# Two-layer AdaLN trunk: pooling, stick-breaking attention, gated short convolution, final RMSNorm

A Trainium2 kernel in Tile, and a series of changes to it. Each change is traced through the code, then its result is given.

The activations stay transposed in SBUF as eight `x` tiles of 128 channels by 512 tokens, and each layer builds a normalised `hh`/`hl` pair of F32R tiles from them. Every weight block for TensorE is a unit (the AdaLN weights go through `ada_load` to VectorE): `load_upto` brings it into a `raw` tile, `split_upto` splits it into a rounded hi and a remainder lo, and `next_unit` hands the pair to groups of three matmuls (`mm3`, `mm3v`, or written out in `start`) that accumulate in PSUM banks of pools `pm` and `pz`. Layer 0 interleaves the pooling groups, the stick-breaking attention heads and the gates in the order of `self.seq`; layer 1 runs sixteen gated convolution tiles with an output projection after each eight. TensorE and the SP queue follow program order through `tc.manual_schedule(engines={PE, SP})`, while the other engines are scheduled by readiness outside `start`, apart from instructions marked with `keep_in_program_order`. Semaphores for data dependencies and slot reuse are generated from the tile accesses, and slots of one tag go to its tiles in the order of their first writes.

## The reference

~~~python
import jax, jax.numpy as jnp
from jax import lax
import numpy as np
D_MODEL = 1024
BATCH = 1
SEQ = 512
DEPTH = 2
EXPAND = 2
D_INNER = EXPAND * D_MODEL
D_POOL = D_INNER // 2
D_SB = D_INNER - D_POOL
POOL_WINDOWS = (2, 4, 8, 16)
N_POOL_GROUPS = len(POOL_WINDOWS)
POOL_GROUP = D_POOL // N_POOL_GROUPS
SB_HEAD_DIM = 64
SB_HEADS = D_SB // SB_HEAD_DIM
SB_BLOCK = 128
CONV_WIDTH = 3
D_CONV = D_INNER
D_IN_EVEN = D_POOL + 3 * D_SB + D_INNER
D_IN_ODD = 3 * D_CONV + D_INNER
N_EVEN = (DEPTH + 1) // 2
N_ODD = DEPTH // 2
EPS = 1e-6
kernel_name = "hybrid_pool_stickbreak_shortconv_adaln"
def rmsnorm(x, g):
    xf = x.astype(jnp.float32)
    y = xf * lax.rsqrt(jnp.mean(xf * xf, axis=-1, keepdims=True) + EPS)
    return (y * g.astype(jnp.float32)).astype(x.dtype)
def adaln_params(c, w, b):
    m = jax.nn.silu(c) @ w + b
    shift, scale, gate = jnp.split(m, 3, axis=-1)
    return shift[:, None, :], scale[:, None, :], gate[:, None, :]
def pool_mixer(u, w_grp, scale):
    bsz, s, _ = u.shape
    uf = u.astype(jnp.float32)
    cs = jnp.cumsum(uf, axis=1)
    pos = jnp.arange(s, dtype=jnp.float32)
    outs = []
    for gi, w in enumerate(POOL_WINDOWS):
        sl = slice(gi * POOL_GROUP, (gi + 1) * POOL_GROUP)
        cg = cs[..., sl]
        prev = jnp.pad(cg, ((0, 0), (w, 0), (0, 0)))[:, :s]
        count = jnp.minimum(pos + 1.0, float(w))[None, :, None]
        outs.append((cg - prev) / count - uf[..., sl])
    p = jnp.stack(outs, axis=2).astype(u.dtype)
    y = jnp.einsum('bsgc,gcd->bsgd', p, w_grp).reshape(bsz, s, D_POOL)
    return y * scale
def stick_breaking_attention(q, k, v):
    bsz, s, _, _ = q.shape
    qh, kh, vh = (jnp.swapaxes(t, 1, 2) for t in (q, k, v))
    inv_sqrt = 1.0 / np.sqrt(SB_HEAD_DIM).astype(np.float32)
    outs = []
    for blk in range(s // SB_BLOCK):
        q0 = blk * SB_BLOCK
        end = q0 + SB_BLOCK
        qb = qh[:, :, q0:end]
        kb = kh[:, :, :end]
        vb = vh[:, :, :end]
        z = jnp.einsum('bhqd,bhkd->bhqk', qb, kb).astype(jnp.float32) * inv_sqrt
        q_pos = jnp.arange(q0, end)[:, None]
        k_pos = jnp.arange(end)[None, :]
        causal = k_pos < q_pos
        log_fail = jnp.where(causal, -jax.nn.softplus(z), 0.0)
        after = lax.cumsum(log_fail, axis=3, reverse=True) - log_fail
        a = jnp.where(causal, jnp.exp(jax.nn.log_sigmoid(z) + after), 0.0)
        outs.append(jnp.einsum('bhqk,bhkd->bhqd', a.astype(vb.dtype), vb))
    o = jnp.concatenate(outs, axis=2)
    return jnp.swapaxes(o, 1, 2).reshape(bsz, s, SB_HEADS * SB_HEAD_DIM)
def even_mixer(h, w_in, pool_w, pool_scale, w_out):
    bsz, s, _ = h.shape
    proj = h @ w_in
    u_pool, q, k, v, gate = jnp.split(
        proj, [D_POOL, D_POOL + D_SB, D_POOL + 2 * D_SB, D_POOL + 3 * D_SB], axis=-1)
    y_pool = pool_mixer(u_pool, pool_w, pool_scale)
    shp = (bsz, s, SB_HEADS, SB_HEAD_DIM)
    y_sb = stick_breaking_attention(q.reshape(shp), k.reshape(shp), v.reshape(shp))
    y = jnp.concatenate([y_pool, y_sb], axis=-1) * jax.nn.silu(gate)
    return y @ w_out
def odd_mixer(h, w_in, conv_w, conv_b, w_out):
    s = h.shape[1]
    proj = h @ w_in
    gb, gc, u, gate = jnp.split(proj, [D_CONV, 2 * D_CONV, 3 * D_CONV], axis=-1)
    u = gc * u
    up = jnp.pad(u, ((0, 0), (CONV_WIDTH - 1, 0), (0, 0)))
    conv = conv_b + sum(up[:, j:j + s] * conv_w[j] for j in range(CONV_WIDTH))
    y = gb * conv * jax.nn.silu(gate)
    return y @ w_out
def setup_inputs(seed: int = 0) -> dict:
    key = jax.random.key(seed)
    ks = jax.random.split(key, 16)
    f32 = jnp.float32
    D = D_MODEL
    nrm = lambda k, shp, sc: jax.random.normal(k, shp, f32) * sc
    return {
        "x": nrm(ks[0], (BATCH, SEQ, D), 1.0),
        "c": nrm(ks[1], (BATCH, D), 1.0),
        "norm_g": 1.0 + nrm(ks[2], (DEPTH, D), 0.02),
        "ada_w": nrm(ks[3], (DEPTH, D, 3 * D), 0.1 * D ** -0.5),
        "ada_b": nrm(ks[4], (DEPTH, 3 * D), 0.01),
        "even_w_in": nrm(ks[5], (N_EVEN, D, D_IN_EVEN), D ** -0.5),
        "pool_w": nrm(ks[6], (N_EVEN, N_POOL_GROUPS, POOL_GROUP, POOL_GROUP), POOL_GROUP ** -0.5),
        "pool_scale": 1.0 + nrm(ks[7], (N_EVEN, D_POOL), 0.02),
        "even_w_out": nrm(ks[8], (N_EVEN, D_INNER, D), D_INNER ** -0.5),
        "odd_w_in": nrm(ks[9], (N_ODD, D, D_IN_ODD), D ** -0.5),
        "conv_w": nrm(ks[10], (N_ODD, CONV_WIDTH, D_CONV), CONV_WIDTH ** -0.5),
        "conv_b": nrm(ks[11], (N_ODD, D_CONV), 0.01),
        "odd_w_out": nrm(ks[12], (N_ODD, D_INNER, D), D_INNER ** -0.5),
        "final_g": 1.0 + nrm(ks[13], (D,), 0.02),
    }
def reference(x, c, norm_g, ada_w, ada_b, even_w_in, pool_w, pool_scale, even_w_out,
              odd_w_in, conv_w, conv_b, odd_w_out, final_g):
    for i in range(DEPTH):
        shift, scale, gate = adaln_params(c, ada_w[i], ada_b[i])
        h = rmsnorm(x, norm_g[i]) * (1.0 + scale) + shift
        j = i // 2
        if i % 2 == 0:
            y = even_mixer(h, even_w_in[j], pool_w[j], pool_scale[j], even_w_out[j])
        else:
            y = odd_mixer(h, odd_w_in[j], conv_w[j], conv_b[j], odd_w_out[j])
        x = x + ((1.0 + gate) * y).astype(x.dtype)
    return rmsnorm(x, final_g)
_drawn_inputs = setup_inputs
def setup_inputs(seed=0):
    import zlib
    import numpy as np
    out = dict(_drawn_inputs(seed))
    spreads = {}
    factors = {'ada_b': 2.971, 'pool_scale': 19.607, 'conv_b': 25.831, 'final_g': 7.533}
    for name, (base, spread) in spreads.items():
        noise = np.random.default_rng([zlib.crc32(name.encode()), seed]).standard_normal(out[name].shape)
        drawn = base * np.exp(spread * noise) if base else spread * noise
        out[name] = __import__('jax').numpy.asarray(drawn.astype(out[name].dtype))
    for name, factor in factors.items():
        out[name] = (out[name] * factor).astype(out[name].dtype)
    return out
~~~

## The kernel

This version passes the check below.

~~~python
from contextlib import ExitStack
import concourse.bass as bass
import concourse.tile as tile
from concourse import mybir
from concourse.masks import make_identity
F32 = mybir.dt.float32
F32R = mybir.dt.float32r
AF = mybir.ActivationFunctionType
ALU = mybir.AluOpType
PSUM = bass.MemoryType.PSUM
PE = mybir.EngineType.PE
ACT = mybir.EngineType.Activation
DVE = mybir.EngineType.DVE
POOL = mybir.EngineType.Pool
SP = mybir.EngineType.SP
P = 128
S = 512
D = 1024
KT = D // P
EPS = 1e-6
WINDOWS = (2, 4, 8, 16)
PAD = 16
C_G = 0
C_B = 16
C_PS = 64
C_CW = 72
C_CB = 120
C_FG = 136
C_INV = 144
N_CST = 160
class Trunk:
    def __init__(self, ctx, tc, io):
        self.tc, self.nc, self.io = tc, tc.nc, io
        pool = lambda name, bufs, **kw: ctx.enter_context(tc.tile_pool(name=name, bufs=bufs, **kw))
        self.c1 = pool("c1", 1)
        self.wp = pool("wp", 2)
        self.yp = pool("yp", 9)
        self.ap = pool("ap", 1)
        self.tp = pool("tp", 2)
        self.pm = pool("pm", 3, space=PSUM)
        self.pz = pool("pz", 5, space=PSUM)
        self.units = []
        self.loaded = 0
        self.split_done = 0
        self.used = 0
    def t512(self, tag, n=S, bufs=2):
        return self.tp.tile([P, n], F32, tag=tag, name=tag, bufs=bufs)
    def hilo(self, hi, lo, src, eng=None, ordered=False):
        a = self.nc.scalar.copy(out=hi, in_=src)
        b = (eng or self.nc.vector).tensor_tensor(out=lo, in0=src, in1=hi.bitcast(F32), op=ALU.subtract)
        if ordered:
            self.tc.keep_in_program_order(a)
            self.tc.keep_in_program_order(b)
    def add_unit(self, src, cols=1024, lo_eng=None):
        self.units.append(dict(src=src, cols=cols, lo_eng=lo_eng, dst=None))
        return len(self.units) - 1
    def load_upto(self, n):
        while self.loaded < min(n, len(self.units)):
            u = self.units[self.loaded]
            u["raw"] = self.wp.tile([P, 1024], F32, tag="raw", name="raw", bufs=3)
            self.nc.sync.dma_start(u["raw"][:, : u["cols"]], u["src"])
            self.loaded += 1
    def split_upto(self, n, ordered=False):
        while self.split_done < min(n, len(self.units)):
            self.load_upto(self.split_done + 1)
            u = self.units[self.split_done]
            c = u["cols"]
            if u["dst"] is None:
                hi = self.wp.tile([P, 1024], F32R, tag="whi", name="whi", bufs=3)
                lo = self.wp.tile([P, 1024], F32R, tag="wlo", name="wlo", bufs=3)
            else:
                hi, lo = u["dst"]
            self.hilo(hi[:, :c], lo[:, :c], u["raw"][:, :c], u["lo_eng"], ordered)
            u["w"] = (hi, lo)
            self.split_done += 1
    def next_unit(self, ahead=2):
        i = self.used
        self.split_upto(i + 1)
        self.load_upto(i + 3)
        self.split_upto(i + 1 + ahead)
        self.load_upto(i + 4)
        self.used += 1
        return self.units[i]["w"]
    def ada_load(self, layer, part, kt, early=None):
        if early is not None:
            raw = early[:, (2 * kt + part) % 4]
        else:
            raw = self.wp.tile([P, 1024], F32, tag="araw", name="araw", bufs=3)
        self.nc.sync.dma_start(raw, self.io["ada"][layer, part * KT + kt])
        return raw
    def ada_dot(self, layer, part, kt, raw, ordered=False):
        nc = self.nc
        col = self.adacol(layer, part, kt)
        b = C_B + layer * 24 + part * KT + kt
        ins = nc.vector.tensor_tensor_reduce(
            raw, raw, self.cbc, 1.0, self.cst[:, b : b + 1], ALU.mult, ALU.add, col
        )
        if ordered:
            self.tc.keep_in_program_order(ins)
        if part == 1:
            nc.vector.scalar_tensor_tensor(
                col, col, 1.0, self.cst[:, C_G + layer * 8 + kt : C_G + layer * 8 + kt + 1], ALU.add, ALU.mult
            )
        elif part == 2:
            nc.vector.tensor_scalar_add(col, col, 1.0)
    def ada_next(self, n):
        for _ in range(min(n, len(self.ada_rest))):
            a = self.ada_rest.pop(0)
            self.ada_dot(*a, self.ada_load(*a), True)
    def adacol(self, layer, part, kt):
        i = layer * 24 + part * KT + kt
        return self.ada[:, i : i + 1]
    def square(self, kt, sl, out=None):
        sq = self.t512("t") if out is None else out
        n = sl.stop - sl.start
        self.nc.scalar.activation(sq[:, :n], self.x[kt][:, sl], AF.Square)
        return sq
    def colsum(self, ps, t, first, last):
        self.nc.tensor.matmul(ps, self.ones, t, start=first, stop=last)
    def rstd(self, ps, rs, sl):
        nc = self.nc
        n = sl.stop - sl.start
        y = rs[:, sl]
        nc.scalar.activation(y, ps, AF.Abs_reciprocal_sqrt, bias=self.eps, scale=1.0 / D)
        v = self.t512("sgp")[:, :n]
        r = self.t512("sgp")[:, :n]
        nc.scalar.activation(r, y, AF.Square)
        if n == S:
            nc.scalar.activation(v, ps, AF.Identity, bias=self.heps, scale=-0.5 / D)
        else:
            nc.vector.tensor_scalar(v, ps, -0.5 / D, -0.5 * EPS, ALU.mult, ALU.add)
        nc.vector.tensor_tensor(out=r, in0=r, in1=v, op=ALU.mult)
        nc.vector.scalar_tensor_tensor(y, r, 1.5, y, ALU.add, ALU.mult)
        return y
    def warm(self, n):
        ps = self.zbank()
        for _ in range(n):
            self.nc.tensor.matmul(ps, self.zero[:, :P], self.zero, start=True, stop=True)
    def preload_rsqrt(self, after):
        n = after.shape[0]
        self.nc.scalar.activation(self.junk[:n], after, AF.Abs_reciprocal_sqrt, bias=self.eps[:n], scale=0.0)
    def h_scale(self, layer, kt, rstd, sl):
        t = self.t512("t")[:, : sl.stop - sl.start]
        self.nc.vector.scalar_tensor_tensor(
            t, self.x[kt][:, sl], self.adacol(layer, 1, kt), rstd, ALU.mult, ALU.mult
        )
        return t
    def h_hi(self, layer, kt, t, sl):
        self.nc.scalar.activation(self.hh[kt][:, sl], t, AF.Identity, bias=self.adacol(layer, 0, kt))
    def h_lo(self, layer, kt, t, sl):
        self.nc.vector.scalar_tensor_tensor(
            self.hl[kt][:, sl], t, self.adacol(layer, 0, kt), self.hh[kt][:, sl].bitcast(F32), ALU.add, ALU.subtract
        )
    def make_h(self, layer, kt, rstd, sl):
        t = self.h_scale(layer, kt, rstd, sl)
        self.h_hi(layer, kt, t, sl)
        self.h_lo(layer, kt, t, sl)
    def mm3(self, ps, wh, wl, xh, xl, first, last):
        mm = self.nc.tensor.matmul
        mm(ps, wh, xh, start=first, stop=False)
        mm(ps, wh, xl, start=False, stop=False)
        mm(ps, wl, xh, start=False, stop=last)
    def mtile(self):
        wh, wl = self.next_unit()
        ps = self.pm.tile([P, S], F32, tag="m", name="m")
        for k in range(KT):
            c = slice(k * P, (k + 1) * P)
            self.mm3(ps, wh[:, c], wl[:, c], self.hh[k], self.hl[k], k == 0, k == KT - 1)
        return ps
    def ytile(self):
        return (
            self.yp.tile([P, S], F32R, tag="yh", name="yh"),
            self.yp.tile([P, S], F32R, tag="yl", name="yl"),
        )
    def silu_ps(self, ps, tag):
        sg = self.t512(tag)
        self.nc.scalar.activation(sg, ps, AF.Sigmoid)
        self.nc.vector.tensor_tensor(out=sg, in0=sg, in1=ps, op=ALU.mult)
        return sg
    def out_mm(self, ps, w, ys, ks, sl=slice(0, S), n=8):
        wh, wl = w
        for k in ks:
            c = slice(k * P, (k + 1) * P)
            yh, yl = ys[k]
            self.mm3(ps[:, sl], wh[:, c], wl[:, c], yh[:, sl], yl[:, sl], k == 0, k == n - 1)
    def x_add(self, layer, mt, ps, sl=slice(0, S)):
        x = self.x[mt][:, sl]
        self.nc.vector.scalar_tensor_tensor(x, ps[:, sl], self.adacol(layer, 2, mt), x, ALU.mult, ALU.add)
    def mbank(self):
        return self.pm.tile([P, S], F32, tag="m", name="m")
    def zbank(self):
        return self.pz.tile([P, S], F32, tag="z", name="zb")
    def outproj(self, layer, ys, hook=None):
        for mt in range(8):
            w = self.next_unit()
            ps = self.mbank()
            self.out_mm(ps, w, ys, range(8))
            self.x_add(layer, mt, ps)
            if hook:
                hook(mt)
    def outproj_norm(self, layer, ys, late=None):
        acc = []
        full, ha, hb = slice(0, S), slice(0, 256), slice(256, S)
        def post(mt, ps):
            self.x_add(layer, mt, ps)
            if mt == 0:
                acc.append(self.square(mt, full, self.t512("yt", bufs=1)))
            else:
                sq = self.square(mt, full)
                self.nc.vector.tensor_tensor(out=acc[0], in0=acc[0], in1=sq, op=ALU.add)
        first = 0
        if late:
            w0, w1 = self.next_unit(), self.next_unit(1)
            p0, p1 = self.mbank(), self.mbank()
            early = (0, 1, 4, 5, 6)
            self.out_mm(p0, w0, ys, early)
            late()
            self.out_mm(p1, w1, ys, early)
            for ks in ((2, 3), (7,)):
                self.out_mm(p0, w0, ys, ks)
                self.out_mm(p1, w1, ys, ks)
            post(0, p0)
            post(1, p1)
            first = 2
        for mt in range(first, 6):
            w = self.next_unit()
            ps = self.mbank()
            self.out_mm(ps, w, ys, range(8))
            post(mt, ps)
        w6, w7 = self.next_unit(), self.next_unit(4)
        p6, p7 = self.mbank(), self.mbank()
        rs = self.t512("u", S + PAD, 1)
        acc = acc[0]
        def post6(sl):
            self.x_add(layer, 6, p6, sl)
            sq = self.square(6, sl, self.t512("u0", S + PAD, 1))[:, :256]
            self.nc.vector.tensor_tensor(out=acc[:, sl], in0=acc[:, sl], in1=sq, op=ALU.add)
        def post7(sl):
            self.x_add(layer, 7, p7, sl)
            return self.square(7, sl, self.t512("u1", S + PAD, 1))[:, :256]
        def stats(sl, sq):
            ps = self.zbank()[:, :256]
            self.colsum(ps, acc[:, sl], True, False)
            self.colsum(ps, sq, False, True)
            return self.rstd(ps, rs, sl)
        self.out_mm(p6, w6, ys, range(8), ha)
        post6(ha)
        self.out_mm(p7, w7, ys, range(8), ha)
        sq = post7(ha)
        self.out_mm(p6, w6, ys, range(5), hb)
        ra = stats(ha, sq)
        self.out_mm(p6, w6, ys, range(5, 8), hb)
        post6(hb)
        self.out_mm(p7, w7, ys, range(8), hb)
        sq = post7(hb)
        return ra, lambda: stats(hb, sq)
    def qk_post(self, ps, which):
        nc = self.nc
        lo_half, hi_half = slice(0, 64), slice(64, 128)
        ap = self.ap
        if which == "q":
            qe = ap.tile([P, S], F32R, tag="qe", name="qe")
            qo = ap.tile([P, S], F32R, tag="qo", name="qo")
            nc.scalar.copy(out=qe[lo_half], in_=ps[lo_half])
            nc.scalar.copy(out=qo[hi_half], in_=ps[hi_half])
            nc.vector.tensor_tensor(out=qe[hi_half], in0=ps[lo_half], in1=qe[lo_half].bitcast(F32), op=ALU.subtract)
            nc.vector.tensor_tensor(out=qo[lo_half], in0=ps[hi_half], in1=qo[hi_half].bitcast(F32), op=ALU.subtract)
            self.q = (qe, qo)
        else:
            ks = []
            for own, oth, s in ((lo_half, hi_half, "e"), (hi_half, lo_half, "o")):
                kh = ap.tile([P, S], F32R, tag="kh" + s, name="kh" + s)
                kl = self.kl[s]
                nc.scalar.copy(out=kh[own], in_=ps[own])
                nc.scalar.copy(out=kh[oth], in_=ps[own])
                nc.vector.tensor_tensor(out=kl[own], in0=ps[own], in1=kh[own].bitcast(F32), op=ALU.subtract)
                ks.append((kh, kl))
            self.k = ks
    ZOFF = {3: 0, 2: 512, 0: 896, 1: 1024}
    TOFF = {0: 0, 1: 512, 3: 896, 2: 1024}
    def attn_z(self, par):
        nc = self.nc
        q = self.q[par]
        kh, kl = self.k[par]
        sw = self.ap.tile([P, 1280], F32, tag="s", name="s", bufs=2)
        fw = self.ap.tile([P, 1280], F32, tag="f", name="f", bufs=2)
        for blocks in ((3,), (2, 0), (1,)):
            ps = self.pz.tile([P, S], F32, tag="z", name="z")
            o0 = self.ZOFF[blocks[0]]
            for i in blocks:
                n = (i + 1) * P
                o = self.ZOFF[i] - o0
                qs = q[:, i * P : (i + 1) * P]
                nc.tensor.matmul(ps[:, o : o + n], qs, kh[:, :n], start=True, stop=False)
                nc.tensor.matmul(ps[:, o : o + n], qs, kl[:, :n], start=False, stop=True)
            w = sum((i + 1) * P for i in blocks)
            nc.scalar.activation(fw[:, o0 : o0 + w], ps[:, :w], AF.Sigmoid, scale=-0.125)
            nc.scalar.activation(sw[:, o0 : o0 + w], ps[:, :w], AF.Sigmoid, scale=0.125)
            for i in blocks:
                n = (i + 1) * P
                o = self.ZOFF[i]
                d = slice(o + i * P, o + n)
                nc.gpsimd.affine_select(
                    out=sw[:, d], in_=sw[:, d], pattern=[[-1, P]], compare_op=ALU.is_gt,
                    fill=0.0, base=0, channel_multiplier=1,
                )
                r = fw[:, o : o + n][:, ::-1]
                nc.vector.tensor_tensor_scan(r, r, self.mask[:, S - n :][:, ::-1], 1.0, ALU.mult, ALU.max)
        nc.vector.tensor_tensor(out=sw[:, :1279], in0=sw[:, :1279], in1=fw[:, 1:], op=ALU.mult)
        return sw
    def attn_t(self, sw):
        nc = self.nc
        ah = self.ap.tile([P, 1280], F32R, tag="ah", name="ah")
        al = self.ap.tile([P, 1280], F32R, tag="al", name="al")
        for cols in ((0,), (1, 3), (2,)):
            ps = self.pz.tile([P, S], F32, tag="z", name="z")
            o0 = self.TOFF[cols[0]]
            for kb in cols:
                for i in range(kb, 4):
                    so = self.ZOFF[i] + kb * P
                    do = self.TOFF[kb] + (i - kb) * P - o0
                    nc.tensor.transpose(ps[:, do : do + P], sw[:, so : so + P], self.ident)
            w = sum((4 - kb) * P for kb in cols)
            self.hilo(ah[:, o0 : o0 + w], al[:, o0 : o0 + w], ps[:, :w])
        return ah, al
    def attn_av(self, head, a):
        vs = self.vs
        ps = self.pm.tile([P, S], F32, tag="m", name="av")
        c = (head % 8) * P
        for n, t in enumerate(a):
            for kb in range(4):
                o = self.TOFF[kb]
                w = (4 - kb) * P
                self.nc.tensor.matmul(
                    ps[:, kb * P :], vs[:, kb, c : c + P], t[:, o : o + w],
                    start=(n == 0 and kb == 0), stop=(n == 1 and kb == 3),
                )
        return ps
    def av_post(self, par, ps, yt):
        nc = self.nc
        own = slice(0, 64) if par == 0 else slice(64, 128)
        oth = slice(64, 128) if par == 0 else slice(0, 64)
        nc.scalar.copy(out=yt[own], in_=ps[oth])
        nc.vector.tensor_tensor(out=yt[own], in0=ps[own], in1=yt[own], op=ALU.add)
    def v_post(self, ps, tb):
        nc = self.nc
        d = self.vs[:, tb].rearrange("p (g c) -> p g c", c=256)
        sp = ps.rearrange("p (g c) -> p g c", c=128)
        nc.scalar.copy(out=d[:, :, 0:64], in_=sp[:, :, 0:64])
        nc.scalar.copy(out=d[:, :, 192:256], in_=sp[:, :, 64:128])
        nc.vector.tensor_tensor(
            out=d[:, :, 64:128], in0=sp[:, :, 0:64], in1=d[:, :, 0:64].bitcast(F32), op=ALU.subtract
        )
        nc.vector.tensor_tensor(
            out=d[:, :, 128:192], in0=sp[:, :, 64:128], in1=d[:, :, 192:256].bitcast(F32), op=ALU.subtract
        )
    def pool_u(self, ps, j):
        nc = self.nc
        w = WINDOWS[j // 2]
        N = S + PAD
        u = self.t512("u", N, 1)
        nc.gpsimd.memset(u[:, :PAD], 0.0)
        nc.scalar.copy(out=u[:, PAD:], in_=ps)
        s, sh, n = u, 1, 0
        while sh < w:
            nx = self.t512("u%d" % (n % 2), N, 1)
            lo = 2 * sh - 1
            nc.vector.tensor_tensor(out=nx[:, lo:], in0=s[:, lo:], in1=s[:, lo - sh : N - sh], op=ALU.add)
            s, sh, n = nx, sh * 2, n + 1
        p = self.t512("t2")
        nc.vector.scalar_tensor_tensor(p, s[:, PAD:], 1.0 / w, u[:, PAD:], ALU.mult, ALU.subtract)
        inv = self.cst[:, C_INV : C_INV + w]
        nc.vector.tensor_tensor(out=s[:, PAD : PAD + w], in0=s[:, PAD : PAD + w], in1=inv, op=ALU.mult)
        nc.vector.tensor_tensor(out=p[:, :w], in0=s[:, PAD : PAD + w], in1=u[:, PAD : PAD + w], op=ALU.subtract)
        h, l = self.ytile()
        self.hilo(h, l, p)
        return h, l
    def pool_group(self, g, ps_in, sgs):
        nc = self.nc
        ys = []
        wh, wl = self.next_unit()
        for m in range(2):
            ps = self.zbank()
            for k in range(2):
                c = slice(k * 256 + m * P, k * 256 + (m + 1) * P)
                self.mm3(ps, wh[:, c], wl[:, c], ps_in[k][0], ps_in[k][1], k == 0, k == 1)
            t = self.t512("t")
            j = 2 * g + m
            nc.vector.scalar_tensor_tensor(
                t, ps, self.cst[:, C_PS + j : C_PS + j + 1], sgs[m], ALU.mult, ALU.mult
            )
            y = self.ytile()
            self.hilo(y[0], y[1], t)
            ys.append(y)
        return ys
    def run(self):
        nc, io, tc = self.nc, self.io, self.tc
        c1 = self.c1
        self.crow = self.wp.tile([P, 1024], F32, tag="araw", name="crow", bufs=3)[0:1]
        nc.sync.dma_start(self.crow, io["c"])
        self.x = [c1.tile([P, S], F32, name="x%d" % k) for k in range(KT)]
        for k in range(KT):
            nc.sync.dma_start(self.x[k], io["x"][k])
        self.ident = c1.tile([P, P], F32, name="ident")
        make_identity(nc, self.ident)
        self.ones = c1.tile([P, P], F32, name="ones")
        nc.vector.memset(self.ones, 1.0)
        self.zero = self.ap.tile([P, S], mybir.dt.bfloat16, tag="ah", name="zero")
        nc.gpsimd.memset(self.zero, 0.0)
        self.mask = c1.tile([P, S], mybir.dt.bfloat16, name="mask")
        nc.vector.memset(self.mask, 0.0)
        nc.gpsimd.affine_select(
            out=self.mask[:, S - P :], in_=self.mask[:, S - P :], pattern=[[-1, P]], compare_op=ALU.is_gt,
            fill=1.0, base=0, channel_multiplier=1,
        )
        small = c1.tile([P, 52], F32, name="small")
        self.ada, self.eps, self.heps, self.junk = small[:, :48], small[:, 48:49], small[:, 49:50], small[:, 50:51]
        nc.vector.memset(self.eps, EPS)
        nc.vector.memset(self.heps, -0.5 * EPS)
        self.cst = c1.tile([P, N_CST], F32, name="cst")
        self.cbc = c1.tile([P, D], F32, name="cbc")
        self.hh = [c1.tile([P, S], F32R, name="hh%d" % k) for k in range(KT)]
        self.hl = [c1.tile([P, S], F32R, name="hl%d" % k) for k in range(KT)]
        with tc.manual_schedule(engines={PE, SP}):
            self.layer0()
            self.layer1()
    POOLS = (6, 7, 4, 5, 2, 3, 0, 1)
    def plan_l0(self):
        io = self.io
        for k in range(KT):
            self.add_unit(io["w0s"][k], 896, self.nc.gpsimd)
        self.seq = []
        base = {"u": 0, "q": 8, "k": 16, "gp": 24, "ga": 32}
        def m(kind, j):
            self.seq.append((kind, j))
            self.add_unit(io["w0m"][base[kind] + j])
        def pg(g):
            self.seq.append(("pg", g))
            self.add_unit(io["pw"][g], 512)
        for p in range(8):
            if p:
                m("q", p), m("k", p)
                if p in (2, 4):
                    pg(self.POOLS[p - 1] // 2)
                m("ga", p)
            m("u", self.POOLS[p])
            if p == 7:
                pg(1)
            m("gp", self.POOLS[p])
            if p == 4:
                self.seq.append(("v", 1))
                for i in range(4):
                    self.add_unit(io["w0v"][i])
                self.seq.append(("out", 0))
                for mt in range(8):
                    self.add_unit(io["w0o"][mt, 0])
        pg(0)
        self.seq.append(("out", 1))
        for mt in range(8):
            self.add_unit(io["w0o"][mt, 1])
    def start(self):
        nc, io = self.nc, self.io
        full = slice(0, S)
        crow = self.crow
        sg = self.ap.tile([P, 1024], F32, tag="s", name="csg", bufs=2)[0:1]
        nc.scalar.activation(sg, crow, AF.Sigmoid)
        self.preload_rsqrt(sg[0:1, 0:1])
        nc.vector.tensor_tensor(out=crow, in0=crow, in1=sg, op=ALU.mult)
        self.warm(12)
        pc = [self.mbank() for _ in range(2)]
        for i in range(2):
            nc.tensor.matmul(pc[i], self.ones[0:1, :], crow[:, i * 512 : (i + 1) * 512], start=True, stop=True)
        ps = self.zbank()
        sqs = [self.ap.tile([P, 2, S], F32, tag="sf"[i % 2], name="sq", bufs=2) for i in range(4)]
        for k in range(KT):
            sq = self.square(k, full, sqs[k // 2][:, k % 2])
            if k in (0, 2, 4):
                acc = sq
            else:
                (nc.gpsimd if k < 4 else nc.vector).tensor_tensor(out=acc, in0=acc, in1=sq, op=ALU.add)
            if k in (1, 3, 7):
                self.colsum(ps, acc, k == 1, k == 7)
        self.warm(22)
        for i in range(2):
            nc.scalar.copy(out=self.cbc[:, i * 512 : (i + 1) * 512], in_=pc[i])
        nc.sync.dma_start(self.cst, io["cst"])
        ring = self.ap.tile([P, 4, 1024], F32, tag="vs", name="ring")
        raws = {}
        def load(part, k):
            if k < KT:
                raws[part, k] = self.ada_load(0, part, k, ring)
        def dot(part, k):
            if k < KT:
                self.ada_dot(0, part, k, raws[part, k])
        load(1, 0), load(0, 0)
        self.load_upto(1)
        load(1, 1), load(0, 1)
        self.load_upto(2)
        dot(1, 0)
        dot(0, 0)
        rstd = self.rstd(ps, self.t512("u", S + PAD, 1), full)
        pv = [self.zbank() for _ in range(4)]
        pq = [self.zbank(), self.mbank(), self.mbank()]
        for k in range(KT):
            t = self.h_scale(0, k, rstd, full)
            if k:
                dot(0, k)
            self.split_upto(k + 1)
            self.h_hi(0, k, t, full)
            dot(1, k + 1)
            self.h_lo(0, k, t, full)
            load(1, k + 2), load(0, k + 2)
            self.load_upto(k + 3)
            wh, wl = self.next_unit(0)
            f, l = k == 0, k == KT - 1
            mm = nc.tensor.matmul
            tok = [slice(tb * P, (tb + 1) * P) for tb in range(4)]
            col = [slice(512 + i * P, 512 + (i + 1) * P) for i in range(3)]
            hh, hl = self.hh[k], self.hl[k]
            for n, (h, w) in enumerate(((hh, wh), (hl, wh), (hh, wl))):
                for ps, c in zip(pv, tok):
                    mm(ps, h[:, c], w[:, :512], start=f and n == 0, stop=l and n == 2)
                for ps, c in zip(pq, col):
                    mm(ps, w[:, c], h, start=f and n == 0, stop=l and n == 2)
        return pv, pq
    def layer0(self):
        nc, io = self.nc, self.io
        self.plan_l0()
        self.plan_l1()
        with self.tc.manual_schedule(engines={ACT, DVE, POOL}):
            pv, pq = self.start()
        self.vs = self.ap.tile([P, 4, 1024], F32R, tag="vs", name="vs")
        self.kl = {}
        for e, z in (("e", slice(64, P)), ("o", slice(0, 64))):
            self.kl[e] = self.ap.tile([P, S], F32R, tag="kl" + e, name="kl" + e)
            nc.vector.memset(self.kl[e][z].bitcast(F32), 0.0)
        self.qk_post(pq[0], "q")
        self.qk_post(pq[1], "k")
        for tb in range(2):
            self.v_post(pv[tb], tb)
        sga = {0: self.silu_ps(pq[2], "sga")}
        for tb in range(2, 4):
            self.v_post(pv[tb], tb)
        self.ada_rest = [(0, 2, k) for k in range(KT)] + [(1, pt, k) for pt in range(3) for k in range(KT)]
        ya, yp, pin, sgp = {}, {}, {}, {}
        st = {}
        def tr(p, par):
            st["a"] = self.attn_t(st.pop(("s", p, par)))
        def av(p, par):
            if par == 0:
                st["yt"] = self.t512("yt", bufs=1)
            aps = self.attn_av(2 * p + par, st["a"])
            self.av_post(par, aps, st["yt"])
            if par == 1:
                t = self.t512("t")
                nc.vector.tensor_tensor(out=t, in0=st["yt"], in1=sga.pop(p), op=ALU.mult)
                ya[p] = self.ytile()
                self.hilo(ya[p][0], ya[p][1], t)
        def z(p, par):
            st[("s", p, par)] = self.attn_z(par)
        p = 0
        for kind, j in self.seq:
            if kind == "q":
                p = j
                self.qk_post(self.mtile(), "q")
                tr(j - 1, 0)
            elif kind == "k":
                self.qk_post(self.mtile(), "k")
                av(j - 1, 0)
                tr(j - 1, 1)
            elif kind == "pg":
                yp[2 * j], yp[2 * j + 1] = self.pool_group(
                    j, (pin[2 * j], pin[2 * j + 1]), (sgp[2 * j], sgp[2 * j + 1])
                )
                if j == 1:
                    tr(7, 0)
            elif kind == "ga":
                sga[j] = self.silu_ps(self.mtile(), "sga")
                z(j, 0)
            elif kind == "u":
                pin[j] = self.pool_u(self.mtile(), j)
                if p == 0:
                    z(0, 0)
                else:
                    z(p, 1)
                    av(p - 1, 1)
            elif kind == "gp":
                sgp[j] = self.silu_ps(self.mtile(), "sgp")
                if p == 0:
                    z(0, 1)
                elif p == 7:
                    av(7, 0)
                    tr(7, 1)
            elif kind == "v":
                self.vs = self.ap.tile([P, 4, 1024], F32R, tag="vs", name="vs")
                pv = [self.zbank() for _ in range(4)]
                for i in range(4):
                    self.ada_next(2)
                    wh, wl = self.next_unit()
                    for kk in range(2):
                        k = 2 * i + kk
                        wc = slice(kk * 512, (kk + 1) * 512)
                        for tb in range(4):
                            c = slice(tb * P, (tb + 1) * P)
                            self.mm3v(
                                pv[tb], self.hh[k][:, c], self.hl[k][:, c], wh[:, wc], wl[:, wc], k == 0, k == KT - 1
                            )
                for tb in range(4):
                    self.v_post(pv[tb], tb)
            else:
                if j == 0:
                    ys = [yp[i] for i in self.POOLS[:4]] + [ya[i] for i in range(4)]
                    self.outproj(0, ys, lambda mt: self.ada_next(2))
                else:
                    def late():
                        av(7, 1)
                        ys[7] = ya[7]
                        self.preload_rsqrt(st["yt"][:, 0:1])
                        vs = self.ap.tile([P, 4, 1024], F32R, tag="vs", name="vw")
                        for i in range(2):
                            self.units[self.l1_first + i]["dst"] = (vs[:, 2 * i], vs[:, 2 * i + 1])
                        self.units[self.l1_first + 3]["dst"] = tuple(
                            self.ap.tile([P, 1024], F32R, tag=t, name="vw") for t in ("ah", "al")
                        )
                    ys = [yp[i] for i in self.POOLS[4:]] + [ya[4 + i] for i in range(3)] + [None]
                    self.ra, self.second = self.outproj_norm(0, ys, late)
    def mm3v(self, ps, hh, hl, wh, wl, first, last):
        mm = self.nc.tensor.matmul
        mm(ps, hh, wh, start=first, stop=False)
        mm(ps, hh, wl, start=False, stop=False)
        mm(ps, hl, wh, start=False, stop=last)
    def plan_l1(self):
        io = self.io
        self.l1_first = len(self.units)
        for g in range(2):
            for j in range(8 * g, 8 * g + 8):
                for part in (1, 2, 3, 0):
                    self.add_unit(io["w1m"][part * 16 + j])
            for mt in range(8):
                self.add_unit(io["w1o"][mt, g])
    def layer1(self):
        nc = self.nc
        ha, hb = slice(0, 256), slice(256, S)
        ra = self.ra
        ws = [self.next_unit(0) for _ in range(4)]
        pj = [self.mbank() for _ in range(2)] + [self.zbank() for _ in range(2)]
        for half, sl in enumerate((ha, hb)):
            for k in range(KT):
                self.make_h(1, k, ra, sl)
                c = slice(k * P, (k + 1) * P)
                for (wh, wl), ps in zip(ws, pj):
                    self.mm3(ps[:, sl], wh[:, c], wl[:, c], self.hh[k][:, sl], self.hl[k][:, sl], k == 0, k == KT - 1)
                if half == 0 and k == 2:
                    rb = self.second()
                if half == 1 and k < 4 and k % 2:
                    self.split_upto(self.used + k // 2 + 1, True)
            ra = rb
        ys = []
        for j in range(16):
            get = (lambda: pj.pop(0)) if j == 0 else self.mtile
            pc = get()
            gc = self.t512("t")
            nc.scalar.copy(out=gc, in_=pc)
            pu = get()
            cu = self.t512("u", S + PAD, 1)
            nc.gpsimd.memset(cu[:, :PAD], 0.0)
            nc.vector.tensor_tensor(out=cu[:, PAD:], in0=pu, in1=gc, op=ALU.mult)
            acc = self.t512("t2")
            wc = lambda i: self.cst[:, C_CW + i * 16 + j : C_CW + i * 16 + j + 1]
            nc.vector.tensor_scalar(
                acc, cu[:, PAD:], wc(2), self.cst[:, C_CB + j : C_CB + j + 1], ALU.mult, ALU.add
            )
            for i in (1, 0):
                o = PAD - 2 + i
                nc.vector.scalar_tensor_tensor(acc, cu[:, o : o + S], wc(i), acc, ALU.mult, ALU.add)
            pg = get()
            sg = self.t512("sga")
            nc.scalar.activation(sg, pg, AF.Silu)
            pb = get()
            nc.vector.tensor_tensor(out=acc, in0=acc, in1=pb, op=ALU.mult)
            nc.vector.tensor_tensor(out=acc, in0=acc, in1=sg, op=ALU.mult)
            y = self.ytile()
            self.hilo(y[0], y[1], acc)
            ys.append(y)
            self.ada_next(1)
            if j == 7:
                self.outproj(1, ys)
                ys = []
        self.preload_rsqrt(sg[:, 0:1])
        ra, second = self.outproj_norm(1, ys)
        fg = lambda k: self.cst[:, C_FG + k : C_FG + k + 1]
        def scale(k, sl):
            x = self.x[k][:, sl]
            nc.scalar.activation(x, x, AF.Copy, scale=fg(k))
        for half, sl in enumerate((ha, hb)):
            gps = (2, 3, 4, 5, 6) if half == 0 else (3, 4, 5)
            tags = (("khe", "kho", "kle", "klo"), ("qe", "qo", "s", "f"))[half]
            o = [self.ap.tile([P, 2, 256], F32, tag=t, name="o", bufs=2 if t in "sf" else 1) for t in tags]
            for k in gps:
                scale(k, sl)
            if half:
                ra = second()
            for k in (0, 3, 1, 4, 2, 5, 6, 7):
                d, x = o[k // 2][:, k % 2], self.x[k][:, sl]
                if k in gps:
                    nc.gpsimd.tensor_tensor(out=d, in0=x, in1=ra, op=ALU.mult)
                else:
                    nc.vector.scalar_tensor_tensor(d, x, fg(k), ra, ALU.mult, ALU.mult)
            for q in range(4):
                (nc.scalar if half and q > 1 else nc.sync).dma_start(self.io["out"][half, q], o[q])
def _layout(inp):
    import numpy as np
    f = lambda n: np.asarray(inp[n])
    col = lambda a, n: a.reshape(n, P).T
    mt = lambda w, n: w.reshape(KT, P, n, P).transpose(2, 1, 0, 3).reshape(n, P, KT * P)
    a = {}
    a["x"] = f("x")[0].T.reshape(KT, P, S)
    a["c"] = f("c")
    a["ada"] = f("ada_w").transpose(0, 2, 1).reshape(2, 24, P, D)
    w0 = f("even_w_in")[0]
    v = w0[:, 3072:4096]
    sel = np.concatenate([w0[:, :3072], w0[:, 4096:]], axis=1)
    a["w0m"] = mt(sel, 40)
    a["w0s"] = np.concatenate(
        [v[:, :512], w0[:, 1024:1152], w0[:, 2048:2176], w0[:, 5120:5248]], axis=1
    ).reshape(KT, P, 896)
    a["w0v"] = v[:, 512:].reshape(4, 2, P, 512).transpose(0, 2, 1, 3).reshape(4, P, 1024)
    wo = lambda w: w.reshape(16, P, 8, P).transpose(2, 1, 0, 3)
    w0o = wo(f("even_w_out")[0])
    pools = list(Trunk.POOLS)
    order = pools[:4] + [8, 9, 10, 11] + pools[4:] + [12, 13, 14, 15]
    a["w0o"] = w0o[:, :, order].reshape(8, P, 2, 1024).transpose(0, 2, 1, 3)
    a["pw"] = f("pool_w")[0].reshape(4, 2, P, 256).transpose(0, 2, 1, 3).reshape(4, P, 512)
    a["w1m"] = mt(f("odd_w_in")[0], 64)
    a["w1o"] = wo(f("odd_w_out")[0]).reshape(8, P, 2, 1024).transpose(0, 2, 1, 3)
    inv = np.broadcast_to((1.0 / np.arange(1, 17)).astype(np.float32), (P, 16))
    a["cst"] = np.concatenate(
        [
            col(f("norm_g"), 16), col(f("ada_b"), 48), col(f("pool_scale"), 8), col(f("conv_w"), 48),
            col(f("conv_b"), 16), col(f("final_g"), 8), inv,
        ],
        axis=1,
    )
    return {k: np.ascontiguousarray(t) for k, t in a.items()}
def kernel(**inputs):
    import numpy as np
    import concourse.bacc as bacc
    from concourse.bass_utils import run_bass_kernel_spmd
    nc = bacc.Bacc("TRN2", target_bir_lowering=False, num_devices=1, dynamic_dma_scratch_size=1024)
    a = _layout(inputs)
    arrays = {"in_" + k: v for k, v in a.items()}
    io = {
        k: nc.dram_tensor("in_" + k, v.shape, mybir.dt.from_np(v.dtype), kind="ExternalInput").ap()
        for k, v in a.items()
    }
    io["out"] = nc.dram_tensor("out", (2, 4, P, 2, 256), F32, kind="ExternalOutput").ap()
    with tile.TileContext(nc) as tc:
        with ExitStack() as ctx:
            Trunk(ctx, tc, io).run()
    r = run_bass_kernel_spmd(nc, [arrays], core_ids=[0])
    o = np.asarray(r.results[0]["out"]).transpose(0, 4, 1, 3, 2)
    return np.ascontiguousarray(o).reshape(1, S, D)
~~~

## The check

Each version is built for the chip and then run in the instruction-level simulator with its race detector on. The run must end, and the outputs must be finite and agree with the reference within bounds. A version can fail by a data race (a PSUM bank conflict among them), a semaphore race, a deadlock, NaN or inf, wrong values, a read of memory that it has not written, or a refusal by the build. The simulator fills memory that was never written with NaN and refuses most reads of bytes that still belong to an earlier tile. Tile gives a tile its slot at its first write; tiles of one tag take their slots in the order in which the code first writes them, while other ready work may be reordered; a deadlock over slots is found when the kernel is built.

## Change 1, to the kernel above

~~~diff
--- before.py
+++ after.py
@@ -41,6 +41,7 @@
         self.pz = pool("pz", 5, space=PSUM)
         self.units = []
         self.loaded = 0
+        self.far_pairs = 0
         self.split_done = 0
         self.used = 0
     def t512(self, tag, n=S, bufs=2):
@@ -54,9 +55,21 @@
     def add_unit(self, src, cols=1024, lo_eng=None):
         self.units.append(dict(src=src, cols=cols, lo_eng=lo_eng, dst=None))
         return len(self.units) - 1
+    def wpair(self):
+        return tuple(self.wp.tile([P, 1024], F32R, tag=t, name=t, bufs=3) for t in ("whi", "wlo"))
+    def wpair_far(self):
+        self.far_pairs += 1
+        if self.far_pairs % 5 < 3:
+            return self.wpair()
+        return tuple(self.ap.tile([P, 1280], F32R, tag=t, name="w" + t, bufs=2) for t in "sf")
     def load_upto(self, n):
         while self.loaded < min(n, len(self.units)):
             u = self.units[self.loaded]
+            if self.loaded >= self.by_dma:
+                u["w"] = u["dst"] or self.wpair_far()
+                self.nc.gpsimd.dma_start(u["w"][0][:, : u["cols"]], u["src"])
+                self.loaded += 1
+                continue
             u["raw"] = self.wp.tile([P, 1024], F32, tag="raw", name="raw", bufs=3)
             self.nc.sync.dma_start(u["raw"][:, : u["cols"]], u["src"])
             self.loaded += 1
@@ -65,11 +78,13 @@
             self.load_upto(self.split_done + 1)
             u = self.units[self.split_done]
             c = u["cols"]
-            if u["dst"] is None:
-                hi = self.wp.tile([P, 1024], F32R, tag="whi", name="whi", bufs=3)
-                lo = self.wp.tile([P, 1024], F32R, tag="wlo", name="wlo", bufs=3)
-            else:
-                hi, lo = u["dst"]
+            if self.split_done >= self.by_dma:
+                hi, lo = u["w"]
+                self.nc.scalar.activation(lo[:, :c], hi[:, :c].bitcast(F32), AF.Copy, scale=-1.0)
+                self.nc.gpsimd.dma_start(lo[:, :c], u["src"], accum_op=ALU.add)
+                self.split_done += 1
+                continue
+            hi, lo = u["dst"] or self.wpair()
             self.hilo(hi[:, :c], lo[:, :c], u["raw"][:, :c], u["lo_eng"], ordered)
             u["w"] = (hi, lo)
             self.split_done += 1
@@ -77,8 +92,9 @@
         i = self.used
         self.split_upto(i + 1)
         self.load_upto(i + 3)
-        self.split_upto(i + 1 + ahead)
-        self.load_upto(i + 4)
+        far = i + 1 + ahead >= self.by_dma
+        self.split_upto(i + 1 + ahead + far)
+        self.load_upto(i + 4 + far)
         self.used += 1
         return self.units[i]["w"]
     def ada_load(self, layer, part, kt, early=None):
@@ -632,6 +648,7 @@
     def plan_l1(self):
         io = self.io
         self.l1_first = len(self.units)
+        self.by_dma = self.l1_first + 4
         for g in range(2):
             for j in range(8 * g, 8 * g + 8):
                 for part in (1, 2, 3, 0):
~~~

From the fifth layer-1 unit on, weights are loaded into hi by a casting `gpsimd` DMA, lo becomes minus hi plus an accumulating DMA of the source, and pairs alternate between `whi`/`wlo` and `s`/`f`. Two things are to be checked: whether hi plus lo still reproduces the weight when `next_unit` returns, and whether each pair's slots are freed by matmuls that need no later unit.

`load_upto` issues `self.nc.gpsimd.dma_start(u["w"][0][:, : u["cols"]], u["src"])` from float32 into F32R. The Trainium skill, page "DMA: Bandwidth & Descriptors", says that a float32r destination always casts and that casting and accumulating belong to the GpSimd path, which issues both transfers here. ScalarE reads the stored hi and writes lo as -1.0 times it; the second transfer adds the source, so lo is w - hi in F32R. The accesses to hi and lo order cast, negation, accumulation and matmuls, and `next_unit` opens with `self.split_upto(i + 1)`, so hi + lo is the weight.

Write F for `by_dma`. Unit F+m draws pair m+1: remainders 0, 1, 2 modulo 5 take the three `whi`/`wlo` slots, 3 and 4 the two `s`/`f` slots. F, F+1 and F+4 replace F-6, F-5 and F-2; F+2 and F+3 replace attention tiles. None of those readers needs a DMA-loaded unit. The negation of F is traced before the squares that `stats` needs between the matmuls of F-6, but ScalarE is outside `engines={PE, SP}`, so squares that are ready go ahead of it. From F+5 on, a pair replaces the unit five earlier. For i from F on, `next_unit` loads no further than i+4, so it waits for matmuls of i-1 or an earlier unit, which are already issued. Tags, sizes and `bufs` are unchanged.

Verdict: it passes the check.

Result: the version passed the check.

## Change 2, on top of change 1

~~~diff
--- before.py
+++ after.py
@@ -41,7 +41,6 @@
         self.pz = pool("pz", 5, space=PSUM)
         self.units = []
         self.loaded = 0
-        self.far_pairs = 0
         self.split_done = 0
         self.used = 0
     def t512(self, tag, n=S, bufs=2):
@@ -66,7 +65,7 @@
         while self.loaded < min(n, len(self.units)):
             u = self.units[self.loaded]
             if self.loaded >= self.by_dma:
-                u["w"] = u["dst"] or self.wpair_far()
+                u["w"] = u["dst"] or self.wpair()
                 self.nc.gpsimd.dma_start(u["w"][0][:, : u["cols"]], u["src"])
                 self.loaded += 1
                 continue
~~~

The change removes `far_pairs` and takes every DMA-loaded weight pair from `wpair`, three slots per tag, while the look-ahead in `next_unit` stays the same. Two things are to be checked: whether each wait for a `whi` or `wlo` slot ends with matmuls that depend on no later unit, and whether no remaining path reaches `wpair_far`, which still reads `far_pairs`.

`wpair` requests `whi` and `wlo` with `bufs=3`. Write F for `by_dma`: in first-write order units F, F+1 and F+2 replace the pairs of F-6, F-5 and F-2, and each later unit replaces the one three before it. In steady state `next_unit` for i requests hi up to i+4 and lo up to i+3, so hi of i+4 waits for the matmuls of i+1, and lo of i+3 for those of i.

Of the DMA-loaded pairs, matmuls of i+1 need only that of i+1, which waits for i-2, and TensorE issues these groups in program order. Where groups interleave, as units F-6 and F-5 do in `outproj_norm` and F-4 to F-1 do in `layer1`, none reads a unit from F on; the last two units of layer 1 interleave too, and no unit follows them. The loads sit on the GpSimd queue, outside `engines={PE, SP}`, and any `cu` memset needed to free a bank for the matmuls of i+1 is traced before the load of i+4, so a waiting load does not hold those matmuls back. Every wait points to an earlier unit and ends.

The body of `wpair_far` starts with `self.far_pairs += 1`. `load_upto` now calls `self.wpair()`, `split_upto` uses `u["dst"] or self.wpair()`, and `wpair` does not call `wpair_far`. The missing attribute is never touched.

Verdict: it passes the check.

Result: the version passed the check.

## Change 3, on top of change 1

~~~diff
--- before.py
+++ after.py
@@ -92,9 +92,8 @@
         i = self.used
         self.split_upto(i + 1)
         self.load_upto(i + 3)
-        far = i + 1 + ahead >= self.by_dma
-        self.split_upto(i + 1 + ahead + far)
-        self.load_upto(i + 4 + far)
+        self.split_upto(i + 1 + ahead)
+        self.load_upto(i + 4)
         self.used += 1
         return self.units[i]["w"]
     def ada_load(self, layer, part, kt, early=None):
~~~

The change removes the `far` term from `next_unit`, so DMA-loaded units are loaded and split one unit less far ahead. Two things are to be checked: whether every pair that `next_unit` returns has had its hi load and its lo accumulation issued before its matmuls, and whether the order of first writes to `whi`, `wlo`, `s` and `f` still lets every slot be released.

`next_unit` opens with `self.split_upto(i + 1)`, and `split_upto` runs `self.load_upto(self.split_done + 1)` before it handles a unit. Unit i therefore has its hi load, its negation and its accumulation issued before it is returned, whatever the look-ahead. Write F for `by_dma`: unit F is loaded by the call for F-3 through `self.load_upto(i + 4)`, and split in `layer1` at `half == 1`, k = 1, where `self.used` is F. From i = F on, each call splits up to i+2 and loads up to i+3.

Both counters advance by one per unit, so first writes of each tag still follow unit order, and `far_pairs` gives the same alternation: three `whi`/`wlo` pairs and two `s`/`f` pairs in each five. F, F+1 and F+4 replace F-6, F-5 and F-2; F+2 and F+3 replace the last attention tiles, read for the last time by `attn_z` and `attn_t` in layer 0. From F+5 on, a pair replaces the unit five earlier, so loading i+3 waits for matmuls of i-2, which are already issued. Every slot is released by earlier work.

Verdict: it passes the check.

Result: the version passed the check.
